# Rotary-table and lambda stages rescheduled into the GLA loop, with their scratch buffers moved to a later SBUF zone

A Trainium2 kernel in raw Bass, reviewed for correctness before it was run.

## The reference

~~~python
import math
import jax, jax.numpy as jnp
from jax import lax
import numpy as np
D_MODEL = 1024
BATCH = 1
SEQ = 1024
DEPTH = 1
CHUNK = 64
Q_BLOCK = 128
D_MIX = D_MODEL
GLA_WIDTH = D_MIX // 2
GLA_HEADS = 4
GLA_DV = GLA_WIDTH // GLA_HEADS
GLA_DK = GLA_DV // 2
GLA_LOWRANK = 16
GLA_TAU = 16.0
DIFF_WIDTH = D_MIX - GLA_WIDTH
DIFF_HEADS = 4
DIFF_DV = DIFF_WIDTH // DIFF_HEADS
DIFF_DQK = DIFF_DV // 2
ROPE_DIM = DIFF_DQK // 4
ROPE_THETA = 500000.0
MEM_LEN = 256
CROSS_HEADS = 4
CROSS_DH = D_MODEL // CROSS_HEADS
EPS = 1e-6
GLA_QK = GLA_HEADS * GLA_DK
DIFF_QK = DIFF_HEADS * 2 * DIFF_DQK
IN_SPLITS = (GLA_QK, GLA_QK, GLA_WIDTH, GLA_WIDTH, GLA_LOWRANK,
             DIFF_QK, DIFF_QK, DIFF_WIDTH, DIFF_WIDTH)
D_IN = 2 * GLA_QK + 2 * GLA_WIDTH + GLA_LOWRANK + 2 * DIFF_QK + 2 * DIFF_WIDTH
kernel_name = "hybrid_gla_diffattn_parallel_heads"
def rmsnorm(x, w):
    xf = x.astype(jnp.float32)
    y = xf * lax.rsqrt(jnp.mean(xf * xf, axis=-1, keepdims=True) + EPS)
    return (y * w.astype(jnp.float32)).astype(x.dtype)
def head_rmsnorm(o, w):
    o = o.astype(jnp.float32)
    return o * lax.rsqrt(jnp.mean(o * o, axis=-1, keepdims=True) + EPS) * w.astype(jnp.float32)
def split_cols(proj):
    outs, start = [], 0
    for width in IN_SPLITS:
        outs.append(proj[..., start:start + width])
        start += width
    return outs
def rope_tables(positions):
    pos = positions.astype(jnp.float32)
    inv_freq = ROPE_THETA ** (-(jnp.arange(0, ROPE_DIM, 2, dtype=jnp.float32) / ROPE_DIM))
    ang = pos[..., None] * inv_freq
    cos = jnp.concatenate([jnp.cos(ang), jnp.cos(ang)], axis=-1)
    sin = jnp.concatenate([jnp.sin(ang), jnp.sin(ang)], axis=-1)
    return cos, sin
def partial_rope(t, cos, sin):
    t = t.astype(jnp.float32)
    rot, rest = t[..., :ROPE_DIM], t[..., ROPE_DIM:]
    half = ROPE_DIM // 2
    r1, r2 = rot[..., :half], rot[..., half:]
    c = cos[:, :, None, None, :]
    s = sin[:, :, None, None, :]
    rotated = rot * c + jnp.concatenate([-r2, r1], axis=-1) * s
    return jnp.concatenate([rotated, rest], axis=-1)
def gla_chunked(q, k, v, g):
    B, S = q.shape[0], q.shape[1]
    N = S // CHUNK
    def to_chunks(t):
        return t.astype(jnp.float32).reshape(B, N, CHUNK, GLA_HEADS, -1).transpose(0, 3, 1, 2, 4)
    q, k, v, g = to_chunks(q), to_chunks(k), to_chunks(v), to_chunks(g)
    q = q * (GLA_DK ** -0.5)
    G = jnp.cumsum(g, axis=3)
    q_dec = q * jnp.exp(G)
    k_inv = k * jnp.exp(-G)
    causal = jnp.tril(jnp.ones((CHUNK, CHUNK), dtype=bool))
    scores = jnp.einsum('bhncd,bhnsd->bhncs', q_dec, k_inv)
    scores = jnp.where(causal, scores, 0.0)
    o_intra = jnp.einsum('bhncs,bhnse->bhnce', scores, v)
    G_last = G[:, :, :, -1:, :]
    kv_chunk = jnp.einsum('bhncd,bhnce->bhnde', k * jnp.exp(G_last - G), v)
    decay = jnp.exp(G_last[:, :, :, 0, :])
    def step(state, inp):
        dec, kv = inp
        return dec[..., None] * state + kv, state
    init = jnp.zeros((B, GLA_HEADS, GLA_DK, GLA_DV), jnp.float32)
    _, states = lax.scan(step, init, (decay.transpose(2, 0, 1, 3), kv_chunk.transpose(2, 0, 1, 3, 4)))
    states = states.transpose(1, 2, 0, 3, 4)
    o_inter = jnp.einsum('bhncd,bhnde->bhnce', q_dec, states)
    o = o_intra + o_inter
    return o.transpose(0, 2, 3, 1, 4).reshape(B, S, GLA_HEADS, GLA_DV)
def diff_attention(q, k, v, lam):
    B, S = q.shape[0], q.shape[1]
    NB = S // Q_BLOCK
    qh = q.astype(jnp.float32).transpose(0, 2, 3, 1, 4)
    kh = k.astype(jnp.float32).transpose(0, 2, 3, 1, 4)
    vh = v.astype(jnp.float32).transpose(0, 2, 1, 3)
    key_chunk = jnp.arange(S) // CHUNK
    q_blocks = qh.reshape(B, DIFF_HEADS, 2, NB, Q_BLOCK, DIFF_DQK).transpose(3, 0, 1, 2, 4, 5)
    scale = DIFF_DQK ** -0.5
    def one_block(args):
        qb, bi = args
        qpos = bi * Q_BLOCK + jnp.arange(Q_BLOCK)
        allowed = key_chunk[None, :] <= (qpos // CHUNK)[:, None]
        s = jnp.einsum('bhmqd,bhmkd->bhmqk', qb, kh) * scale
        s = jnp.where(allowed, s, -jnp.inf)
        p = jax.nn.softmax(s, axis=-1)
        a = p[:, :, 0] - lam * p[:, :, 1]
        return jnp.einsum('bhqk,bhke->bhqe', a, vh)
    o = lax.map(one_block, (q_blocks, jnp.arange(NB)))
    return o.transpose(1, 0, 3, 2, 4).reshape(B, S, DIFF_HEADS, DIFF_DV)
def cross_attention(h, mem_n, w_q, w_kv, w_o):
    B, S, _ = h.shape
    M = mem_n.shape[1]
    q = (h @ w_q).reshape(B, S, CROSS_HEADS, CROSS_DH)
    kv = mem_n @ w_kv
    k = kv[..., :D_MODEL].reshape(B, M, CROSS_HEADS, CROSS_DH)
    v = kv[..., D_MODEL:].reshape(B, M, CROSS_HEADS, CROSS_DH)
    s = jnp.einsum('bqhd,bkhd->bhqk', q, k).astype(jnp.float32) * (CROSS_DH ** -0.5)
    p = jax.nn.softmax(s, axis=-1).astype(v.dtype)
    o = jnp.einsum('bhqk,bkhd->bqhd', p, v).reshape(B, S, D_MODEL)
    return o @ w_o
def setup_inputs(seed: int = 0) -> dict:
    key = jax.random.key(seed)
    ks = jax.random.split(key, 24)
    f32 = jnp.float32
    nrm = lambda k, shape, scale: jax.random.normal(k, shape, f32) * scale
    x = jax.random.normal(ks[0], (BATCH, SEQ, D_MODEL), f32)
    mem = jax.random.normal(ks[1], (BATCH, MEM_LEN, D_MODEL), f32)
    start = jax.random.randint(ks[2], (BATCH, 1), 0, 1024, dtype=jnp.int32)
    positions = (start + jnp.arange(SEQ, dtype=jnp.int32)[None, :]).astype(jnp.int32)
    return {
        "x": x,
        "mem": mem,
        "positions": positions,
        "norm_mix_w": 1.0 + nrm(ks[3], (DEPTH, D_MODEL), 0.02),
        "w_in": nrm(ks[4], (DEPTH, D_MODEL, D_IN), D_MODEL ** -0.5),
        "w_alpha2": nrm(ks[5], (DEPTH, GLA_LOWRANK, GLA_QK), GLA_LOWRANK ** -0.5),
        "b_alpha2": nrm(ks[6], (DEPTH, GLA_QK), 0.1),
        "gla_norm_w": 1.0 + nrm(ks[7], (DEPTH, GLA_DV), 0.02),
        "lam_q1": nrm(ks[8], (DEPTH, DIFF_DQK), 0.1),
        "lam_k1": nrm(ks[9], (DEPTH, DIFF_DQK), 0.1),
        "lam_q2": nrm(ks[10], (DEPTH, DIFF_DQK), 0.1),
        "lam_k2": nrm(ks[11], (DEPTH, DIFF_DQK), 0.1),
        "diff_norm_w": 1.0 + nrm(ks[12], (DEPTH, DIFF_DV), 0.02),
        "w_out": nrm(ks[13], (DEPTH, D_MIX, D_MODEL), D_MIX ** -0.5),
        "norm_cross_w": 1.0 + nrm(ks[14], (DEPTH, D_MODEL), 0.02),
        "norm_mem_w": 1.0 + nrm(ks[15], (DEPTH, D_MODEL), 0.02),
        "w_cq": nrm(ks[16], (DEPTH, D_MODEL, D_MODEL), D_MODEL ** -0.5),
        "w_ckv": nrm(ks[17], (DEPTH, D_MODEL, 2 * D_MODEL), D_MODEL ** -0.5),
        "w_co": nrm(ks[18], (DEPTH, D_MODEL, D_MODEL), D_MODEL ** -0.5),
        "final_norm_w": 1.0 + nrm(ks[19], (D_MODEL,), 0.02),
    }
def reference(x, mem, positions, norm_mix_w, w_in, w_alpha2, b_alpha2, gla_norm_w,
              lam_q1, lam_k1, lam_q2, lam_k2, diff_norm_w, w_out,
              norm_cross_w, norm_mem_w, w_cq, w_ckv, w_co, final_norm_w):
    B, S, _ = x.shape
    f32 = jnp.float32
    cos, sin = rope_tables(positions)
    for l in range(DEPTH):
        h = rmsnorm(x, norm_mix_w[l])
        proj = h @ w_in[l]
        gq, gk, gv, ggate, ga, dq, dk, dv, dgate = split_cols(proj)
        g_logit = (ga @ w_alpha2[l] + b_alpha2[l]).astype(f32)
        g = jax.nn.log_sigmoid(g_logit) / GLA_TAU
        o_gla = gla_chunked(gq.reshape(B, S, GLA_HEADS, GLA_DK),
                            gk.reshape(B, S, GLA_HEADS, GLA_DK),
                            gv.reshape(B, S, GLA_HEADS, GLA_DV),
                            g.reshape(B, S, GLA_HEADS, GLA_DK))
        o_gla = head_rmsnorm(o_gla, gla_norm_w[l]) * jax.nn.silu(
            ggate.astype(f32).reshape(B, S, GLA_HEADS, GLA_DV))
        lam_init = 0.8 - 0.6 * math.exp(-0.3 * l)
        lam = (jnp.exp(jnp.sum(lam_q1[l].astype(f32) * lam_k1[l].astype(f32)))
               - jnp.exp(jnp.sum(lam_q2[l].astype(f32) * lam_k2[l].astype(f32))) + lam_init)
        q = partial_rope(dq.reshape(B, S, DIFF_HEADS, 2, DIFF_DQK), cos, sin)
        k = partial_rope(dk.reshape(B, S, DIFF_HEADS, 2, DIFF_DQK), cos, sin)
        o_diff = diff_attention(q, k, dv.reshape(B, S, DIFF_HEADS, DIFF_DV), lam)
        o_diff = head_rmsnorm(o_diff, diff_norm_w[l]) * (1.0 - lam_init) * jax.nn.silu(
            dgate.astype(f32).reshape(B, S, DIFF_HEADS, DIFF_DV))
        mixed = jnp.concatenate([o_gla.reshape(B, S, GLA_WIDTH),
                                 o_diff.reshape(B, S, DIFF_WIDTH)], axis=-1).astype(x.dtype)
        x = x + mixed @ w_out[l]
        hc = rmsnorm(x, norm_cross_w[l])
        mem_n = rmsnorm(mem, norm_mem_w[l])
        x = x + cross_attention(hc, mem_n, w_cq[l], w_ckv[l], w_co[l])
    return rmsnorm(x, final_norm_w)
_drawn_inputs = setup_inputs
def setup_inputs(seed=0):
    import zlib
    import numpy as np
    out = dict(_drawn_inputs(seed))
    spreads = {}
    factors = {'norm_mix_w': 3.011,
     'b_alpha2': 3.294,
     'gla_norm_w': 7.163,
     'lam_k1': 8.0,
     'lam_q2': 8.0,
     'diff_norm_w': 8.0,
     'norm_cross_w': 8.0,
     'norm_mem_w': 8.0,
     'final_norm_w': 2.838}
    for name, (base, spread) in spreads.items():
        noise = np.random.default_rng([zlib.crc32(name.encode()), seed]).standard_normal(out[name].shape)
        drawn = base * np.exp(spread * noise) if base else spread * noise
        out[name] = __import__('jax').numpy.asarray(drawn.astype(out[name].dtype))
    for name, factor in factors.items():
        out[name] = (out[name] * factor).astype(out[name].dtype)
    return out
~~~

## The kernel before

This version passed the check below.

Parts that the change does not touch are left out, as marked.

~~~python
import math
from contextlib import ExitStack
import numpy as np
from concourse import mybir
F32 = mybir.dt.float32
F32R = mybir.dt.float32r
BF16 = mybir.dt.bfloat16
I32 = mybir.dt.int32
U32 = mybir.dt.uint32
ALU = mybir.AluOpType
ACT = mybir.ActivationFunctionType
AX = mybir.AxisListType
P = 128
S, D, M = 1024, 1024, 256
TT, KT, MT = S // P, D // P, M // P
EPS = 1e-6
CH = 64
GH, GDK, GDV, RANK = 4, 64, 128, 16
DH_N, DQK, DV = 4, 64, 128
XH, XD = 4, 256
ROPE, THETA = 16, 500000.0
LAM_INIT = 0.8 - 0.6 * math.exp(0.0)
NPAIR = GH // 2
NCH = S // CH
GLA_STEPS, DIFF_STEPS = NPAIR * TT, DH_N * TT
NEG = -1e30
C_GQ, C_GK, C_GV, C_GG, C_GA, C_DQ = 0, 256, 512, 1024, 1536, 1552
WC = 512
NW = 13
NRAW = 4
NSTAGE = 4
NV = 11
GROUPS = [("gqk",)] + [("gla", p) for p in range(NPAIR)] + [("diff", h) for h in range(DH_N)]
GROUPS += [("ck", 0), ("ck", 1), ("cv", 0), ("cv", 1), ("out", 0), ("out", 1)]
GROUPS += [("cq", 0), ("cq", 1), ("cq", 0), ("co", 0), ("co", 1), ("cq", 1), ("co", 0), ("co", 1)]
def group_stages():
    use = [[("G0", n, k) for n in range(2) for k in range(KT)]]
    use += [[("proj", p * TT + t) for t in range(TT)] for p in range(NPAIR)]
    use += [[("proj", GLA_STEPS + h * TT + t) for t in range(TT)] for h in range(DH_N)]
    use += [[("K", 4 * g + c) for c in range(4)] for g in range(2)]
    use += [[("V", g, m) for m in range(MT)] for g in range(2)]
    use += [[("X", g, t) for t in range(TT)] for g in range(2)]
    asked = [[[("Q", half, 2 * g + c // 2, c % 2) for c in range(4)] for g in range(2)] for half in range(2)]
    mapped = [[[("C", half, g, t) for t in range(TT // 2)] for g in range(2)] for half in range(2)]
    return use + [*asked[0], asked[1][0], *mapped[0], asked[1][1], *mapped[1]]
def stages():
    def tr(t):
        return [("tr", t, 0), ("tr", t, 1)]
    def normed(t):
        return [("sq", t), ("scale", t)]
    plan = [("zeros",), *normed(0), ("sq", 1), ("scale", 1), *normed(2), *tr(0), ("pos",), ("vec",), ("sq", 3), *tr(1)]
    plan += [("scale", 3), ("const",), *tr(2), ("w", 0), *tr(3), ("w", 1), *normed(4), ("w", 2), *normed(5), ("ga", 0)]
    plan += [("w", 3), *normed(6), ("w", 4), *normed(7), ("G0", 0, 0), ("z", 0), ("gate", 0), ("G0", 0, 1), *tr(4)]
    plan += [("w", 5), ("G0", 0, 2), *tr(5), ("w", 6), ("gsum", 0), ("G0", 0, 3), *tr(6), ("w", 7), ("G0", 0, 4), *tr(7)]
    plan += [("gexp", 0), ("G0", 0, 5), ("gdec", 0), ("ang",), ("w", 8), ("G0", 0, 6), ("w", 9), ("G0", 0, 7), ("w", 10)]
    plan += [("G0e", 0, c) for c in range(4)]
    plan += [("ga", 1), *normed(TT), ("w", 11), ("sin",), ("G0", 1, 0), ("z", 1), ("w", 12), ("gate", 1), ("G0", 1, 1)]
    plan += [*normed(TT + 1), ("rope",), ("G0", 1, 2), *tr(TT), ("w", 13), ("gsum", 1), ("G0", 1, 3), ("w", 14)]
    plan += [("G0", 1, 4), *tr(TT + 1), ("gexp", 1), ("w", 15), ("gdec", 1), ("G0", 1, 5), ("glaprep",), ("qk", 0)]
    plan += [("G0", 1, 6), ("kdT", 0), ("G0", 1, 7)] + [("G0e", 1, c) for c in range(4)]
    plan.append(("proj", 0))
    for s in range(GLA_STEPS):
        if s:
            plan.append(("ovar", s - 1))
        plan.extend([("sc", s), ("kv", s)])
        if s + 1 < GLA_STEPS:
            plan.extend([("qk", s + 1), ("kdT", s + 1)])
        if s:
            plan.append(("ofin", s - 1))
        plan.extend([("proj", s + 1), ("o", s)])
    plan.extend([("ovar", GLA_STEPS - 1), ("proj", GLA_STEPS + 1), ("ofin", GLA_STEPS - 1), ("TQK", 0)])
    def turned_maps(i):
        return [("T", i, g) for g in range(i % TT // 4 + 1)]
    last = DIFF_STEPS - 1
    plan.extend([("S", 0), ("E", 0), ("comb", 0), ("TQK", 1), ("proj", GLA_STEPS + 2)])
    for i in range(last):
        plan.append(("S", i + 1))
        plan.extend([("pvvar", i - 1)] if i else [])
        plan.extend(turned_maps(i))
        if i + 2 < DIFF_STEPS:
            plan.append(("TQK", i + 2))
        plan.extend([("pvfin", i - 1)] if i else [])
        plan.extend([("E", i + 1), ("comb", i + 1)])
        if i + 3 < DIFF_STEPS:
            plan.append(("proj", GLA_STEPS + i + 3))
        if i == last - 2:
            plan.append(("K", 0))
        plan.append(("PV", i))
    plan.extend([("K", 1), ("pvvar", last - 1), *turned_maps(last), ("pvfin", last - 1), ("K", 2), ("PV", last)])
    plan.extend([("pvvar", last), ("pvfin", last), ("Ke", 0)])
    plan.extend([("loadm", 0), ("loadm", 1), ("K", 3), ("Ke", 1), ("Ke", 2), ("Ke", 3)])
    fill = [[("K", c), ("Ke", c)] for c in range(4, 8)] + [[("V", g, m)] for g in range(2) for m in range(MT)]
    for t in range(TT):
        plan.extend(fill[t])
        plan.extend(("MT", t, kk) for kk in range(2))
        if t + 2 < TT:
            plan.append(("loadm", t + 2))
    plan.extend(("loadx", t) for t in range(TT))
    plan.append(("loadw",))
    for t in range(TT):
        plan.append(("X", 0, t))
    for t in range(TT):
        plan.extend([("X", 1, t), ("nsq", t)])
        if 1 <= t <= 4:
            plan.extend(("HT", t - 1, kk) for kk in range(2))
    def query(u, d):
        return ("Q", u // XH, u % XH, d)
    def split(u, d):
        return ("Qe", u // XH, u % XH, d)
    def head(kind, u):
        return (kind, u // XH, u % XH)
    def turned(u):
        return [(*head("PT", u), m) for m in range(MT)]
    def mixed_values(u):
        return [(*head("O", u), d) for d in range(2)]
# ... lines 116 to 140 left out
def with_weights(plan):
    use = group_stages()
    place = {stage: n for n, stage in enumerate(plan)}
    def behind(stage):
        n = place[stage]
        if stage[0] == "proj" and stage[1] > GLA_STEPS:
            while plan[n][0] != "E":
                n += 1
        elif stage[0] == "proj":
            ends = ("o",)
            while n + 1 < len(plan) and not (plan[n][0] in ends and plan[n + 1][0] not in ends):
# ... lines 152 to 156 left out
    for g in range(2, len(use)):
        before = use[g - 1]
        early = NW - KT
        for k in range(KT):
            where = before[(k + 1) * len(before) // (early + 1)] if k < early and len(before) > 4 else (
                before[min(k // 2, len(before) - 2)] if k < early else before[-1])
            if k >= early and where[0] == "proj" and where[1] > GLA_STEPS:
                i = where[1] - GLA_STEPS - 3
                where = ("PV", i) if k == early else ("T", i + 1, (i + 1) % TT // 4)
# ... lines 166 to 169 left out
    for stage in plan:
        out.append(stage)
        out.extend(sorted(after.get(stage, [])))
    order = [stage[1] for stage in out if stage[0] == "w"]
    assert order == sorted(order)
    return out
PLAN = with_weights(stages())
SEEN = {}
NTH = {}
for _stage in PLAN:
    SEEN[_stage[0]] = SEEN.get(_stage[0], 0) + 1
    NTH[_stage] = SEEN[_stage[0]]
def at(kind, *which):
# ... lines 183 to 189 left out
TR = rings({"T", "MT", "HT", "PT"})
PJ = rings({"K", "V", "X", "Q", "O", "C"})
PJ_BANKS = (0, 2, 3, 1)
GROUP_OF = {stage: g for g, use in enumerate(group_stages()) for stage in use}
FIRST_USE = {use[0] for use in group_stages()} | {("Ca", 1, 0, 0)}
LAST_USE = {use[-1] for use in group_stages()}
SPLIT = rings({"Ke", "V", "Qe", "O"})
def late_banks():
# ... lines 198 to 206 left out
    for stage in PLAN:
        if stage[0] == "Ca":
            stage = ("C", *stage[1:])
        if stage in PJ and stage not in before:
            before[stage] = held.get(bank[stage])
            held[bank[stage]] = stage
    return bank, before
LATE_BANK, LATE_BEFORE = late_banks()
# ... lines 215 to 222 left out
def build(nc, a, out):
    with ExitStack() as ctx:
        def sb(name, shape, dt=F32, stack=ctx):
            return stack.enter_context(nc.sbuf_tensor(name, shape, dt))
        def sem(name):
            return ctx.enter_context(nc.semaphore(name))
        bank0 = ctx.enter_context(nc.psum_tensor("bank0", [P, 512], F32))
        bank1 = ctx.enter_context(nc.psum_tensor("bank1", [P, 512], F32))
        wide = ctx.enter_context(nc.psum_tensor("banks2to5", [P, 4, 512], F32))
        last2 = ctx.enter_context(nc.psum_tensor("banks6to7", [P, 2, 512], F32))
# ... lines 233 to 245 left out
        scale_out = sb("scale_out", [P, 2])
        rope_c = sb("rope_c", [P, TT, ROPE])
        rope_s = sb("rope_s", [P, TT, ROPE])
        neg_lam = sb("neg_lam", [P, 1])
        neg_half = sb("neg_half", [P, 4])
# ... lines 251 to 259 left out
        rs_o = sb("rs_o", [P, 2, 2])
        decay = sb("decay", [P, NPAIR, NCH])
        rot_c = sb("rot_c", [P, 4, ROPE])
        rot_s = sb("rot_s", [P, 4, ROPE])
        neg_max = sb("neg_max", [P, 2, 2])
        neg_maxs = sb("neg_maxs", [P, 2, 2])
        exp_sum = sb("exp_sum", [P, 2, 2])
        inv_sum = sb("inv_sum", [P, 1])
        map_ratio = sb("map_ratio", [P, 1])
        eps_sum = sb("eps_sum", [P, 2])
        x_negmax = sb("x_negmax", [P, 4])
        x_negmaxs = sb("x_negmaxs", [P, 4])
        x_sum = sb("x_sum", [P, 4])
        x_inv = sb("x_inv", [P, 4])
        part1 = ExitStack()
        memT_hi = sb("memT_hi", [P, KT, M], F32R, part1)
        memT_lo = sb("memT_lo", [P, KT, M], F32R, part1)
        gate = sb("gate", [P, 512], F32, part1)
        mix_out = sb("mix_out", [P, 512], F32, part1)
        tanh_g = sb("tanh_g", [P, 256], F32, part1)
        o_f = sb("o_f", [P, 2, 2, P], F32, part1)
        pv_f = sb("pv_f", [P, 2, P], F32, part1)
        zone_z = ExitStack()
        q_dec = sb("q_dec", [P, NPAIR, S], F32, zone_z)
        k_inv = sb("k_inv", [P, NPAIR, S], F32, zone_z)
        k_end = sb("k_end", [P, NPAIR, S], F32, zone_z)
        zone_z.close()
        qkT_hi = sb("qkT_hi", [P, 2, S], F32R, part1)
        qkT_lo = sb("qkT_lo", [P, 2, S], F32R, part1)
        prob = sb("prob", [P, 2, S], F32, part1)
        zone_a = ExitStack()
        stage_in = sb("stage_in", [P, NSTAGE, D], F32, zone_a)
        g_u = sb("g_u", [P, NPAIR, 512], F32, zone_a)
        g_l = sb("g_l", [P, NPAIR, 512], F32, zone_a)
        g_keep = sb("g_keep", [P, 512], F32, zone_a)
        ga_raw = sb("ga_raw", [P, KT, RANK], F32, zone_a)
        ga_both = sb("ga_both", [P, KT, P], F32R, zone_a)
        gaT = sb("gaT", [2 * RANK, 512], F32, zone_a)
        wa2 = sb("wa2", [2 * RANK, GH * GDK], F32, zone_a)
        lam_in = sb("lam_in", [P, 4, DQK], F32, zone_a)
        lam_pr = sb("lam_pr", [P, 2, DQK], F32, zone_a)
        lam_s = sb("lam_s", [P, 4], F32, zone_a)
        vec_rows = sb("vec_rows", [28, P], F32, zone_a)
        pos_i = sb("pos_i", [TT, P], I32, zone_a)
        pos_rows = sb("pos_rows", [TT, P], F32, zone_a)
        pos_f = sb("pos_f", [P, TT], F32, zone_a)
        ang = sb("ang", [P, TT, ROPE // 2], F32, zone_a)
        ang_k = sb("ang_k", [P, TT, ROPE // 2], I32, zone_a)
        ang_f = sb("ang_f", [P, TT, ROPE // 2], F32, zone_a)
        ang2 = sb("ang2", [P, 2, TT, ROPE // 2], F32, zone_a)
        ang_w = sb("ang_w", [P, 2, TT, ROPE // 2], F32, zone_a)
        sin2 = sb("sin2", [P, 2, TT, ROPE // 2], F32, zone_a)
        zone_a.close()
        dv2 = sb("dv2", [P, NV, 2, P], F32R, part1)
        qk_tok = sb("qk_tok", [P, 2, 4, DQK], F32, part1)
        zone_b = ExitStack()
        q_hi = sb("q_hi", [P, 2, 4, CH], F32R, zone_b)
        q_lo = sb("q_lo", [P, 2, 4, CH], F32R, zone_b)
        k_hi = sb("k_hi", [P, 2, P], F32R, zone_b)
        k_lo = sb("k_lo", [P, 2, P], F32R, zone_b)
        ke_hi = sb("ke_hi", [P, 2, P], F32R, zone_b)
        ke_lo = sb("ke_lo", [P, 2, P], F32R, zone_b)
        v2 = sb("v2", [P, 2, 2, 256], F32R, zone_b)
        sc_f = sb("sc_f", [P, 2, P], F32, zone_b)
        sc_hi = sb("sc_hi", [P, 2, P], F32R, zone_b)
        sc_lo = sb("sc_lo", [P, 2, P], F32R, zone_b)
        state = sb("state", [P, 2, 256], F32, zone_b)
        st2 = sb("st2", [P, 4, 2, 256], F32R, zone_b)
        zone_b.close()
        prT_hi = sb("prT_hi", [P, TT, P], F32R, part1)
        prT_lo = sb("prT_lo", [P, TT, P], F32R, part1)
        part1.close()
        x_res = sb("x_res", [P, TT, D])
        ck_hi = sb("ck_hi", [P, KT, M], F32R)
        ck_lo = sb("ck_lo", [P, KT, M], F32R)
        cv_hi = sb("cv_hi", [P, MT, D], F32R)
        cv_lo = sb("cv_lo", [P, MT, D], F32R)
        cq_hi = sb("cq_hi", [P, 2, 512], F32R)
        cq_lo = sb("cq_lo", [P, 2, 512], F32R)
        cpT_hi = sb("cpT_hi", [P, MT, 512], F32R)
        cpT_lo = sb("cpT_lo", [P, MT, 512], F32R)
        tile_a = sb("tile_a", [P, D])
        tile_b = sb("tile_b", [P, D])
        mixed = nc.dram_tensor("mixed", (S, D), F32, kind="Internal").ap()
        d_vec = sem("vectors_loaded")
        d_ga = sem("gate_weights_loaded")
        d_lam = sem("lambda_vectors_loaded")
        pos_dve, vec_pe, vec_dve = sem("position_rows"), sem("vectors_turned"), sem("vectors_ready")
        d_stage = [sem(f"input_tile_loaded{j}") for j in range(NSTAGE)]
        d_raw = [sem(f"weight_loaded{j}") for j in range(NRAW)]
        d_mixg = [sem(f"gla_mix_stored{j}") for j in range(2)]
        d_mixd = [sem(f"diff_mix_stored{j}") for j in range(4)]
        d_tile = [sem(f"mixed_tile_loaded{j}") for j in range(2)]
        d_xres = [sem(f"residual_loaded{j}") for j in range(TT)]
        d_fw = sem("final_weights_loaded")
        d_out = sem("out_stored")
        pool_c = sem("pool_consts")
        dve_c = sem("dve_consts")
        act_c = sem("act_consts")
        dve_step = sem("dve_step")
        act_step = sem("act_step")
        sq_sum, var_ok, rs_ok, scaled = sem("in_squares"), sem("in_var"), sem("in_rsqrt"), sem("in_scaled")
        tr_pe, tr_act, tr_dve = sem("inT_pe"), sem("inT_hi"), sem("inT_lo")
        w_act, w_dve, w_used = sem("w_hi_ready"), sem("w_lo_ready"), sem("w_used")
        ga_pe, ga_dve = sem("gaT_pe"), sem("gaT_copied")
        z_pe, z_act, ls_act, gG_dve, gD_dve, ge_act, ge_dve = (sem(n) for n in (
            "gate_logits_pe", "gate_logits_read", "log_term_ready", "gate_cumsum", "gate_to_end",
            "gate_exps", "gate_decay"))
        g0_pe, g0_dve = sem("gqk_pe"), sem("gqk_done")
        prep_dve = sem("gla_zeros")
        qk_act, qk_dve = sem("gla_qk_hi"), sem("gla_qk_lo")
        kd_pe, kd_act, kd_dve = sem("kendT_pe"), sem("kendT_hi"), sem("kendT_lo")
        pj_pe, pj_act, pj_dve = sem("proj_pe"), sem("proj_act"), sem("proj_dve")
        sc_pe, sc_cp, sc_act, sc_dve = sem("gla_scores_pe"), sem("gla_masked"), sem("gla_scores_hi"), sem("gla_scores_lo")
# ... lines 374 to 446 left out
        def _(sp):
# ... lines 448 to 479 left out
            for stage in PLAN:
                kind, *w = stage
                if kind == "tr" and w[1] == 1 and w[0] + NSTAGE < TT + MT:
                    sp.wait_ge(tr_pe, at("tr", w[0], 1))
                    load_input(w[0] + NSTAGE)
                elif kind == "w":
# ... lines 486 to 526 left out
        def _(pool):
# ... lines 528 to 540 left out
            for stage in PLAN:
                kind, *w = stage
                if kind == "sq":
                    c = slice(w[0], w[0] + 1)
                    rsqrt(rs_in[:, c], var_in[:, c], 1, var_ok, at("sq", w[0]), rs_ok)
                elif kind == "o":
                    j = w[0] % 2
# ... lines 548 to 558 left out
        def _(act):
# ... lines 560 to 565 left out
            def square(src, total, sem_done, value):
# ... lines 567 to 570 left out
                squared.append((sem_done, value))
            def copy(dst, src, scale=1.0):
                return act.activation(dst, src, ACT.Copy, scale=scale)
            for stage in PLAN:
                kind, *w = stage
                if kind == "sin":
                    act.wait_ge(dve_c, 3)
                    act.activation(sin2[:, :, :, :], ang2[:, :, :, :], ACT.Sin).then_inc(act_c, 1)
                    act.activation(lam_s[:, 2:4], lam_s[:, 0:2], ACT.Exp).then_inc(act_c, 1)
                elif kind == "sq":
                    t = w[0]
                    act.wait_ge(d_stage[t % NSTAGE], 16 * (t // NSTAGE + 1))
                    square(stage_in[:, t % NSTAGE, :], sq_in[:, t:t + 1], sq_sum, at("sq", t))
                elif kind == "tr":
                    hi, _ = input_dest(*w)
                    act.wait_ge(tr_pe, at(*stage))
                    ps = input_bank(*w).rearrange("p (j c) -> p j c", j=4)
                    copy(hi, ps).then_inc(tr_act, 1)
                elif kind == "w":
# ... lines 590 to 594 left out
                    if n == 7 * KT + 2 * 2 * KT:
                        act.wait_ge(dve_c, 5)
                    _, scale = weight_tile(n)
                    copy(w_hi[:, n % NW, :], w_raw[:, n % NRAW, :],
                         1.0 if scale is None else scale).then_inc(w_act, 1)
                elif kind == "gate":
                    n = w[0]
                    act.wait_ge(z_pe, at("z", n))
# ... lines 603 to 608 left out
                    then_wait(act.activation(g_l[:, :, :], g_u[:, :, :], ACT.Abs))
                    then_wait(act.activation(g_l[:, :, :], g_l[:, :, :], ACT.Exp, scale=-1.0))
                    act.activation(g_l[:, :, :], g_l[:, :, :], ACT.Ln, bias=1.0).then_inc(ls_act, 1)
                elif kind == "gexp":
                    n = w[0]
                    c = slice(512 * n, 512 * n + 512)
                    act.wait_ge(gG_dve, n + 1)
                    act.activation(q_dec[:, :, c], g_l[:, :, :], ACT.Exp, scale=1.0 / 16).then_inc(ge_act, 1)
                    act.activation(k_inv[:, :, c], g_l[:, :, :], ACT.Exp, scale=-1.0 / 16).then_inc(ge_act, 1)
                    act.wait_ge(gD_dve, n + 1)
                    act.activation(k_end[:, :, c], g_u[:, :, :], ACT.Exp, scale=1.0 / 16).then_inc(ge_act, 1)
                elif kind == "qk":
                    s = w[0]
                    p, t = divmod(s, TT)
                    if s == 0:
                        act.wait_ge(prep_dve, 1)
                        act.wait_ge(g0_dve, 4)
                        act.wait_ge(tr_pe, at("tr", TT + 1, 1))
                    if s >= 2:
                        act.wait_ge(o_pe, at("o", s - 2))
                    copy(q_hi[:, s % 2, 0:4:3, :], q_dec[:, p, cols(t)].rearrange("p (j c) -> p j c", j=2))
                    copy(k_hi[:, s % 2, :], k_inv[:, p, cols(t)]).then_inc(qk_act, 1)
                elif kind == "kdT":
# ... lines 632 to 635 left out
                    copy(ke_hi[:, s % 2, :], bank1[:, 0:P]).then_inc(kd_act, 1)
                elif kind == "proj" and w[0] < GLA_STEPS:
                    s = w[0]
                    act.wait_ge(pj_pe, s + 1)
# ... lines 640 to 642 left out
                    if s:
                        act.wait_ge(pj_dve, s)
                    act.activation(tanh_g[:, :], bank0[:, 256:512], ACT.Tanh, scale=0.5).then_inc(pj_act, 1)
                elif kind == "sc":
                    s = w[0]
# ... lines 648 to 658 left out
                elif kind == "o":
                    s = w[0]
                    act.wait_ge(o_sum, s + 1)
                    for hh in range(2):
                        square(o_f[:, s % 2, hh, :], sq_o[:, s % 2, hh:hh + 1], o_act, 2 * s + hh + 1)
                elif kind == "proj":
                    s = w[0]
                    i = s - GLA_STEPS
                    act.wait_ge(pj_pe, s + 1)
                    wait(act, tq_pe, i - 1)
                    copy(qk_tok[:, i % 2, :, ROPE:DQK],
                         bank0[:, 0:256].rearrange("p (j c) -> p j c", j=4)[:, :, ROPE:DQK])
                    wait(act, pv_pe, i - NV + TT)
                    copy(dv2[:, i % NV, 0, :], bank0[:, 256:384])
                    act.wait_ge(pj_dve, s)
                    act.activation(tanh_g[:, 0:P], bank0[:, 384:512], ACT.Tanh, scale=0.5).then_inc(pj_act, 1)
                elif kind == "TQK":
                    i = w[0]
# ... lines 677 to 698 left out
                elif kind == "E":
# ... lines 700 to 704 left out
                    for m in range(2):
                        last = act.activation(
                            prob[:, m, 0:n], wide[:, 2 * m:2 * m + 2, :].rearrange("p j c -> p (j c)")[:, 0:n],
                            ACT.Exp, scale=DQK ** -0.5, bias=neg_maxs[:, i % 2, m:m + 1],
                            accum_out=exp_sum[:, i % 2, m:m + 1])
                    last.then_inc(s_act, 1)
# ... lines 711 to 714 left out
                elif kind in ("Ke", "V", "Qe", "O"):
# ... lines 716 to 723 left out
                    if kind == "Qe" and w[0] + w[1]:
                        prev = ("SC", w[0], w[1] - 1) if w[1] else ("SC", 0, XH - 1)
                        act.wait_ge(x_pe, at(*prev))
                    hi, _, ps, scale = late_job(job)
                    copy(hi, ps, 1.0 if scale is None else scale).then_inc(pr_act, 1)
                elif kind == "nsq":
                    t = w[0]
# ... lines 731 to 733 left out
                elif kind == "soft":
# ... lines 735 to 740 left out
                    for j in range(4):
                        t = 4 * w[0] + j
                        last = act.activation(
                            tile_a[:, M * j:M * j + M], wide[:, 2 + j // 2, M * (j % 2):M * (j % 2) + M],
                            ACT.Exp, scale=rs_x[:, t:t + 1], bias=x_negmaxs[:, j:j + 1],
                            accum_out=x_sum[:, j:j + 1])
                    last.then_inc(x_act, 1)
# ... lines 748 to 752 left out
        def _(dve):
            steps = [0]
            def then_wait(ins):
                steps[0] += 1
                ins.then_inc(dve_step, 1)
                dve.wait_ge(dve_step, steps[0])
            def lo_part(dst, src, hi, scale=None):
                if scale is None:
                    return dve.tensor_tensor(dst, src, hi.bitcast(F32), ALU.subtract)
                return dve.scalar_tensor_tensor(dst, src, scale, hi.bitcast(F32), ALU.mult, ALU.subtract)
            for stage in PLAN:
                kind, *w = stage
                if kind == "zeros":
                    dve.memset(ga_both[:, :, 2 * RANK:P].bitcast(F32), 0.0)
                    dve.memset(row_pick[:, :], 0.0)
# ... lines 768 to 772 left out
                    then_wait(dve.memset(g_keep[:, :].rearrange("p (j c) -> p j c", c=CH)[:, :, 0], 0.0))
                elif kind == "pos":
                    dve.wait_ge(d_vec, 16 * 7)
                    dve.tensor_copy(pos_rows[:, :], pos_i[:, :]).then_inc(pos_dve, 1)
                elif kind == "vec":
                    dve.wait_ge(vec_pe, 1)
                    then_wait(dve.tensor_copy(vecs[:, :], banks[5][:, 0:28]))
                    dve.tensor_copy(pos_f[:, :], banks[5][:, 28:36]).then_inc(vec_dve, 1)
                elif kind == "const":
                    dve.wait_ge(d_ga, 16 * 3)
                    then_wait(dve.tensor_tensor(ga_raw[:, :, :], ga_raw[:, :, :],
# ... lines 784 to 786 left out
                    lo_part(ga_lo, ga_raw[:, :, :], ga_hi).then_inc(dve_c, 1)
                elif kind == "ang":
                    dve.wait_ge(d_lam, 16 * 4)
                    then_wait(dve.tensor_tensor(lam_pr[:, :, :], lam_in[:, 0:4:2, :], lam_in[:, 1:4:2, :], ALU.mult))
                    dve.tensor_reduce(lam_s[:, 0:2], lam_pr[:, :, :], AX.X, ALU.add).then_inc(dve_c, 1)
                    dve.wait_ge(vec_dve, 1)
                    inv = (THETA ** (-np.arange(0, ROPE, 2, dtype=np.float32) / ROPE)).astype(np.float32)
                    for j in range(ROPE // 2):
                        last = dve.tensor_scalar(ang[:, :, j], pos_f[:, :], float(inv[j]), None, ALU.mult)
                    then_wait(last)
                    then_wait(dve.tensor_scalar(ang_k[:, :, :], ang[:, :, :], 1.0 / (2 * math.pi), None, ALU.mult))
                    then_wait(dve.tensor_copy(ang_f[:, :, :], ang_k[:, :, :]))
                    turn1 = 6.28125
                    turn2 = round((2 * math.pi - turn1) * 2 ** 17) / 2 ** 17
                    turn3 = 2 * math.pi - turn1 - turn2
                    for part in (turn1, turn2, turn3):
                        then_wait(dve.scalar_tensor_tensor(ang[:, :, :], ang_f[:, :, :], -part, ang[:, :, :],
                                                           ALU.mult, ALU.add))
                    dve.tensor_scalar(ang2[:, 0, :, :], ang[:, :, :], math.pi / 2, None, ALU.add)
                    then_wait(dve.tensor_copy(ang2[:, 1, :, :], ang[:, :, :]))
                    for op, by in ((ALU.is_gt, math.pi), (ALU.is_lt, -math.pi)):
                        then_wait(dve.tensor_scalar(ang_w[:, :, :, :], ang2[:, :, :, :], by, None, op))
                        then_wait(dve.scalar_tensor_tensor(ang2[:, :, :, :], ang_w[:, :, :, :], -2 * by,
                                                           ang2[:, :, :, :], ALU.mult, ALU.add))
                    dve.tensor_scalar(ang2[:, :, :, :], ang2[:, :, :, :], 3.1415925, -3.1415925,
                                      ALU.min, ALU.max).then_inc(dve_c, 1)
                elif kind == "rope":
                    dve.wait_ge(act_c, 1)
                    h = ROPE // 2
                    dve.tensor_copy(rope_c[:, :, 0:h], sin2[:, 0, :, :])
                    dve.tensor_copy(rope_c[:, :, h:ROPE], sin2[:, 0, :, :])
                    dve.tensor_scalar(rope_s[:, :, 0:h], sin2[:, 1, :, :], -1.0, None, ALU.mult)
                    dve.tensor_copy(rope_s[:, :, h:ROPE], sin2[:, 1, :, :]).then_inc(dve_c, 1)
                    dve.tensor_scalar(scale_out[:, 0:1], nw_head[:, 0:1], 0.5, None, ALU.mult)
                    dve.tensor_scalar(scale_out[:, 1:2], nw_head[:, 1:2], 0.5 * (1.0 - LAM_INIT), None,
                                      ALU.mult).then_inc(dve_c, 1)
                    dve.wait_ge(act_c, 2)
                    then_wait(dve.scalar_tensor_tensor(neg_lam[:, :], lam_s[:, 3:4], -LAM_INIT, lam_s[:, 2:3],
                                                       ALU.add, ALU.subtract))
                elif kind == "sq":
                    t = w[0]
                    dve.wait_ge(sq_sum, at("sq", t))
                    dve.tensor_scalar(var_in[:, t:t + 1], sq_in[:, t:t + 1], 1.0 / D, EPS,
                                      ALU.mult, ALU.add).then_inc(var_ok, 1)
                elif kind == "scale":
                    t = w[0]
                    dve.wait_ge(rs_ok, at("sq", t))
                    dve.tensor_scalar(stage_in[:, t % NSTAGE, :], stage_in[:, t % NSTAGE, :], rs_in[:, t:t + 1], None,
                                      ALU.mult).then_inc(scaled, 1)
                elif kind == "tr":
                    hi, lo = input_dest(*w)
                    dve.wait_ge(tr_act, at(*stage))
                    lo_part(lo, input_bank(*w).rearrange("p (j c) -> p j c", j=4), hi).then_inc(tr_dve, 1)
                elif kind == "w":
                    n = w[0]
                    dve.wait_ge(w_act, n + 1)
                    _, scale = weight_tile(n)
                    lo_part(w_lo[:, n % NW, :], w_raw[:, n % NRAW, :], w_hi[:, n % NW, :],
                            scale).then_inc(w_dve, 1)
                elif kind == "ga":
                    dve.wait_ge(ga_pe, at(*stage))
                    dve.tensor_copy(gaT[:, :], banks[3][0:2 * RANK, :]).then_inc(ga_dve, 1)
                elif kind == "gsum":
# ... lines 850 to 858 left out
                    G = g_l[:, :, :].rearrange("p a (j c) -> p (a j) c", c=CH)
                    dve.tensor_tensor(g_u[:, :, :].rearrange("p a (j c) -> p (a j) c", c=CH),
                                      G[:, :, CH - 1:CH].to_broadcast([P, NCH, CH]), G,
                                      ALU.subtract).then_inc(gD_dve, 1)
                elif kind == "gdec":
                    n = w[0]
                    dve.wait_ge(ge_act, 3 * n + 3)
# ... lines 866 to 881 left out
                elif kind == "glaprep":
                    dve.wait_ge(pool_c, 6)
                    dve.wait_ge(tr_pe, at("tr", TT + 1, 1))
                    dve.wait_ge(tr_act, at("tr", TT + 1, 1))
                    dve.wait_ge(z_pe, 2)
                    dve.wait_ge(ga_pe, 2)
# ... lines 888 to 898 left out
                elif kind == "kdT":
                    s = w[0]
                    dve.wait_ge(kd_act, s + 1)
                    lo_part(ke_lo[:, s % 2, :], bank1[:, 0:P], ke_hi[:, s % 2, :]).then_inc(kd_dve, 1)
                elif kind == "proj" and w[0] < GLA_STEPS:
                    s = w[0]
                    dve.wait_ge(pj_act, s + 1)
                    lo_part(v2[:, s % 2, 1, :], bank0[:, 0:256], v2[:, s % 2, 0, :])
                    wait(dve, of_dve, s - 1)
                    dve.scalar_tensor_tensor(gate[:, 256 * (s % 2):256 * (s % 2) + 256], tanh_g[:, :], 1.0,
                                             bank0[:, 256:512], ALU.add, ALU.mult).then_inc(pj_dve, 1)
                elif kind == "sc":
# ... lines 911 to 945 left out
                elif kind == "ofin":
# ... lines 947 to 951 left out
                    for hh in range(2):
                        c = slice(256 * j + P * hh, 256 * j + P * hh + P)
                        last = dve.scalar_tensor_tensor(mix_out[:, c], o_f[:, j, hh, :],
                                                        rs_o[:, j, hh:hh + 1], gate[:, c], ALU.mult, ALU.mult)
                    last.then_inc(of_dve, 1)
                elif kind == "proj":
                    s = w[0]
                    i = s - GLA_STEPS
# ... lines 960 to 965 left out
                    wait(dve, pf_dve, i - 3)
                    dve.scalar_tensor_tensor(gate[:, P * (i % 4):P * (i % 4) + P], tanh_g[:, 0:P], 1.0,
                                             bank0[:, 384:512], ALU.add, ALU.mult)
                    ps = bank0[:, 0:256].rearrange("p (j c) -> p j c", j=4)
                    rot = qk_tok[:, i % 2, :, 0:ROPE]
                    h = ROPE // 2
                    cs, sn = (x[:, t, :].unsqueeze(1).to_broadcast([P, 4, ROPE]) for x in (rope_c, rope_s))
                    wait(dve, tq_pe, i - 1)
                    dve.tensor_tensor(rot_s[:, :, 0:h], ps[:, :, h:ROPE], sn[:, :, 0:h], ALU.mult)
                    dve.tensor_tensor(rot_s[:, :, h:ROPE], ps[:, :, 0:h], sn[:, :, h:ROPE], ALU.mult)
                    then_wait(dve.tensor_tensor(rot_c[:, :, :], ps[:, :, 0:ROPE], cs, ALU.mult))
                    dve.tensor_tensor(rot, rot_c[:, :, :], rot_s[:, :, :], ALU.add).then_inc(pj_dve, 1)
                elif kind == "TQK":
# ... lines 979 to 1026 left out
                elif kind in ("Ke", "V", "Qe", "O"):
                    job = (kind[0], *w) if kind in ("Ke", "Qe") else stage
                    hi, lo, ps, scale = late_job(job)
                    dve.wait_ge(pr_act, SPLIT[stage] + 1)
                    lo_part(lo, ps, hi, scale).then_inc(pr_dve, 1)
                elif kind in ("X", "C"):
                    g, t = w[-2], w[-1] + (4 * w[0] if kind == "C" else 0)
# ... lines 1034 to 1067 left out
        def _(pe):
# ... lines 1069 to 1107 left out
            for stage in PLAN:
# ... lines 1109 to 1115 left out
                elif kind == "tr":
                    t, kk = w
                    pe.wait_ge(scaled, at("scale", t))
                    wait(pe, tr_dve, at(*stage) - 4)
                    if t % 2 and t > 3:
# ... lines 1121 to 1125 left out
                elif kind == "ga":
                    n = w[0]
                    pe.wait_ge(dve_c, 1)
                    pe.wait_ge(tr_dve, at("tr", 4 * n + 3, 1))
                    wait(pe, z_act, n)
                    c = slice(512 * n, 512 * n + 512)
# ... lines 1132 to 1141 left out
                elif kind == "G0":
                    n, k = w
                    t = slice(512 * n, 512 * n + 512)
                    if k == 0:
                        pe.wait_ge(tr_dve, at("tr", 4 * n + 3, 1))
                    if n == 0:
                        pe.wait_ge(w_dve, k + 1)
# ... lines 1149 to 1160 left out
                elif kind == "kdT":
                    s = w[0]
                    p, t = divmod(s, TT)
                    if s == 0:
                        pe.wait_ge(g0_dve, 4)
                        pe.wait_ge(tr_dve, at("tr", TT, 1))
                    wait(pe, kd_dve, s)
                    pe.transpose(bank1[:, 0:P], k_end[:, p, cols(t)], ident[:, :]).then_inc(kd_pe, 1)
                elif kind == "proj":
                    s = w[0]
                    wait(pe, pj_dve, s)
                    if s == 0:
                        pe.wait_ge(tr_dve, at("tr", TT + 1, 1))
                    last = project(stage, bank0[:, :], activations(cols(s % TT)),
                                   lambda k, slot: (w_hi[:, slot, :], w_lo[:, slot, :]))
# ... lines 1176 to 1362 left out
NAMES = ["x", "mem", "positions", "norm_mix_w", "w_in", "w_alpha2", "b_alpha2", "gla_norm_w", "lam_q1", "lam_k1",
         "lam_q2", "lam_k2", "diff_norm_w", "w_out", "norm_cross_w", "norm_mem_w", "w_cq", "w_ckv", "w_co",
         "final_norm_w"]
def kernel(**inputs):
# ... lines 1367 to 1370 left out
    for name in NAMES:
        array = np.ascontiguousarray(inputs[name])
        arrays[f"in_{name}"] = array
        args[name] = nc.dram_tensor(f"in_{name}", array.shape, mybir.dt.from_np(array.dtype),
                                    kind="ExternalInput").ap()
    out = nc.dram_tensor("out", (1, S, D), F32, kind="ExternalOutput").ap()
# ... lines 1377 to 1380 left out
~~~

## The change

The change takes the rotary angle, sine and table stages (`ang`, `sin`, `rope`) out of the crowded opening of the kernel. It spreads them over GLA steps 2, 4 and 6, where the tables are still ready long before the differential heads use them. The position and angle scratch must now live longer, so `pos_f` through `sin2` move from `zone_a` to the end of `zone_b`, behind `st2`. The `pos`, `vec` and `const` stages also shift slightly later, so that the first input tiles are transposed sooner.

~~~diff
--- before.py
+++ after.py
@@ -47,28 +47,29 @@
     def tr(t):
         return [("tr", t, 0), ("tr", t, 1)]
     def normed(t):
         return [("sq", t), ("scale", t)]
-    plan = [("zeros",), *normed(0), ("sq", 1), ("scale", 1), *normed(2), *tr(0), ("pos",), ("vec",), ("sq", 3), *tr(1)]
-    plan += [("scale", 3), ("const",), *tr(2), ("w", 0), *tr(3), ("w", 1), *normed(4), ("w", 2), *normed(5), ("ga", 0)]
+    plan = [("zeros",), *normed(0), ("sq", 1), ("scale", 1), *normed(2), *tr(0), ("sq", 3), *tr(1)]
+    plan += [("pos",), ("scale", 3), *tr(2), ("vec",), ("w", 0), ("const",), *tr(3), ("w", 1), *normed(4), ("w", 2), *normed(5), ("ga", 0)]
     plan += [("w", 3), *normed(6), ("w", 4), *normed(7), ("G0", 0, 0), ("z", 0), ("gate", 0), ("G0", 0, 1), *tr(4)]
     plan += [("w", 5), ("G0", 0, 2), *tr(5), ("w", 6), ("gsum", 0), ("G0", 0, 3), *tr(6), ("w", 7), ("G0", 0, 4), *tr(7)]
-    plan += [("gexp", 0), ("G0", 0, 5), ("gdec", 0), ("ang",), ("w", 8), ("G0", 0, 6), ("w", 9), ("G0", 0, 7), ("w", 10)]
+    plan += [("gexp", 0), ("G0", 0, 5), ("gdec", 0), ("w", 8), ("G0", 0, 6), ("w", 9), ("G0", 0, 7), ("w", 10)]
     plan += [("G0e", 0, c) for c in range(4)]
-    plan += [("ga", 1), *normed(TT), ("w", 11), ("sin",), ("G0", 1, 0), ("z", 1), ("w", 12), ("gate", 1), ("G0", 1, 1)]
-    plan += [*normed(TT + 1), ("rope",), ("G0", 1, 2), *tr(TT), ("w", 13), ("gsum", 1), ("G0", 1, 3), ("w", 14)]
+    plan += [("ga", 1), *normed(TT), ("w", 11), ("G0", 1, 0), ("z", 1), ("w", 12), ("gate", 1), ("G0", 1, 1)]
+    plan += [*normed(TT + 1), ("G0", 1, 2), *tr(TT), ("w", 13), ("gsum", 1), ("G0", 1, 3), ("w", 14)]
     plan += [("G0", 1, 4), *tr(TT + 1), ("gexp", 1), ("w", 15), ("gdec", 1), ("G0", 1, 5), ("glaprep",), ("qk", 0)]
     plan += [("G0", 1, 6), ("kdT", 0), ("G0", 1, 7)] + [("G0e", 1, c) for c in range(4)]
     plan.append(("proj", 0))
+    rotary = {2: [("ang",)], 4: [("sin",)], 6: [("rope",)]}
     for s in range(GLA_STEPS):
         if s:
             plan.append(("ovar", s - 1))
         plan.extend([("sc", s), ("kv", s)])
         if s + 1 < GLA_STEPS:
             plan.extend([("qk", s + 1), ("kdT", s + 1)])
         if s:
             plan.append(("ofin", s - 1))
-        plan.extend([("proj", s + 1), ("o", s)])
+        plan.extend([("proj", s + 1), *rotary.get(s, []), ("o", s)])
     plan.extend([("ovar", GLA_STEPS - 1), ("proj", GLA_STEPS + 1), ("ofin", GLA_STEPS - 1), ("TQK", 0)])
     def turned_maps(i):
         return [("T", i, g) for g in range(i % TT // 4 + 1)]
     last = DIFF_STEPS - 1
@@ -301,15 +302,8 @@
         lam_s = sb("lam_s", [P, 4], F32, zone_a)
         vec_rows = sb("vec_rows", [28, P], F32, zone_a)
         pos_i = sb("pos_i", [TT, P], I32, zone_a)
         pos_rows = sb("pos_rows", [TT, P], F32, zone_a)
-        pos_f = sb("pos_f", [P, TT], F32, zone_a)
-        ang = sb("ang", [P, TT, ROPE // 2], F32, zone_a)
-        ang_k = sb("ang_k", [P, TT, ROPE // 2], I32, zone_a)
-        ang_f = sb("ang_f", [P, TT, ROPE // 2], F32, zone_a)
-        ang2 = sb("ang2", [P, 2, TT, ROPE // 2], F32, zone_a)
-        ang_w = sb("ang_w", [P, 2, TT, ROPE // 2], F32, zone_a)
-        sin2 = sb("sin2", [P, 2, TT, ROPE // 2], F32, zone_a)
         zone_a.close()
         dv2 = sb("dv2", [P, NV, 2, P], F32R, part1)
         qk_tok = sb("qk_tok", [P, 2, 4, DQK], F32, part1)
         zone_b = ExitStack()
@@ -324,8 +318,15 @@
         sc_hi = sb("sc_hi", [P, 2, P], F32R, zone_b)
         sc_lo = sb("sc_lo", [P, 2, P], F32R, zone_b)
         state = sb("state", [P, 2, 256], F32, zone_b)
         st2 = sb("st2", [P, 4, 2, 256], F32R, zone_b)
+        pos_f = sb("pos_f", [P, TT], F32, zone_b)
+        ang = sb("ang", [P, TT, ROPE // 2], F32, zone_b)
+        ang_k = sb("ang_k", [P, TT, ROPE // 2], I32, zone_b)
+        ang_f = sb("ang_f", [P, TT, ROPE // 2], F32, zone_b)
+        ang2 = sb("ang2", [P, 2, TT, ROPE // 2], F32, zone_b)
+        ang_w = sb("ang_w", [P, 2, TT, ROPE // 2], F32, zone_b)
+        sin2 = sb("sin2", [P, 2, TT, ROPE // 2], F32, zone_b)
         zone_b.close()
         prT_hi = sb("prT_hi", [P, TT, P], F32R, part1)
         prT_lo = sb("prT_lo", [P, TT, P], F32R, part1)
         part1.close()
~~~

## The check

The check is the build for the chip, then a run in the instruction-level simulator with its race detector on. The run must end, and the outputs must be finite and agree with the reference within bounds. The ways it can end:

A. it passes
B. a data race: two accesses to the same memory (SBUF, PSUM or DRAM) that nothing orders, a PSUM bank conflict among them
C. a semaphore race: a wait that different increments can meet, or an increment or clear that is not ordered with a wait and can change what the wait sees
D. deadlock or hang: instructions wait on each other for ever, whether the build finds the cycle, the simulator stops, or the run times out
E. NaN or inf turns up in an output or on the way
F. wrong values: finite, but they differ from the reference by more than the check allows
G. a read of memory that was never written or still holds another tile's data, or an access out of bounds
H. the build refuses the kernel: no space, an operand or instruction that the hardware rules do not allow, or a check of the builder such as low-precision accumulation
I. the chip stops the program with an error

## The review, before the run

**Highest risk: lifetimes across the two zones.** `zone_a` closes before `dv2`, `qk_tok` and `zone_b` are allocated, so they reuse its bytes. The moved stages touch more than the moved buffers. `ang` still reads `lam_in` and writes `lam_pr` and `lam_s[:, 0:2]`. `sin` reads and writes `lam_s`, and `rope` reads `lam_s[:, 2:4]`. All three tensors remain in `zone_a`.

Offsets per partition from the zone base:
- `stage_in` ends at 16384, `g_u`/`g_l` at 24576, `g_keep` at 26624, `ga_raw` at 27136, `ga_both` at 31232, `gaT` at 33280 and `wa2` at 34304.
- `lam_in` is 34304–35328, `lam_pr` 35328–35840, and `lam_s` starts at 35840.
- On the other side, `dv2` takes 11264 and `qk_tok` 2048, so `zone_b` starts at 13312.
- `q_hi`/`q_lo` end at 17408, the `k_*`/`ke_*` tiles at 21504, `v2` at 25600, the `sc_*` tiles at 28672 and `state` at 30720.
- `st2` is 30720–38912.

All three lambda tensors therefore lie inside `st2`, across the end of slot 1 and in slot 2. Small alignment padding does not change that. The moved tensors start at 38912, past both `st2` and the shortened `zone_a`, so they are clean.

**What ordered this before.** DVE ran `ang`, with `dve.wait_ge(d_lam, 16 * 4)`, and `rope`, with `dve.wait_ge(act_c, 2)`, ahead of `glaprep`. The lambda DMAs had landed and every lambda access was over before the first `st2` write.

Now the only `d_lam` wait shown is in `ang`, after `kv` 0, 1 and 2. Four slots of running state will have covered slots 1 and 2 by then. The visible `glaprep` waits (`pool_c`, `tr_pe`, `tr_act`, `z_pe`, `ga_pe`) do not include `d_lam`. The DMA write of `lam_in` and the GLA writes of `st2` therefore have no ordering edge through `d_lam`. The Trainium skill's page "DMA: Bandwidth & Descriptors" says that only the full semaphore count shows the data has landed. An early issue does not order it.

A second doubtful pair is `sin` at step 4. ACT waits for `dve_c` 3 and touches `lam_s`, which is `st2[:, 2, 1, 0:4]`. If slots rotate by chunk, `kv` 4 writes slots 1 and 2. ACT's last visible wait on DVE is `pj_dve` ≥ 5, which is `proj` 4, before `kv` 4. The DVE low-part write and the ACT access would be unordered.

**Values, if no race is reported.** `ang` would multiply state remnants instead of the lambda vectors, and `lam_pr` would overwrite state awaiting a GLA matmul. If `kv` 6 rewrites slot 2, `rope` would read state remnants for `neg_lam`. The output would be wrong.

**Checked and found safe.**
- `dve_c` still counts 1 (`const`), 2 and 3 (`ang`), 4 and 5 (`rope`). ACT's wait for 5 is at weight tile 88, the first `out` tile, well after step 6.
- `act_c` 1 and 2 come from `sin` at step 4 and are awaited by `rope` at step 6, so there is no cycle.
- `pos` follows `tr(1)` and `vec` follows `tr(2)` on every engine. `const` still precedes `ga` 0, which waits for `dve_c` 1.
- `pos_f` is written in `vec` and read in `ang`, with nothing overlapping it between.
- `rope_c`, `rope_s`, `neg_lam` and `scale_out` are permanent and first used after `rope` at step 6.
- `prT_hi`/`prT_lo` occupy 13312–21504, clear of the angle scratch.
- Bank 5 for `vec` is read by DVE before the weight splits that release G0. The hidden `input_bank` is assumed not to use it.

**Space.** `zone_b` now ends at 41248, where `zone_a` used to end near 39744. The first part totals about 90400 bytes against about 90112 for the second, so the peak grows by some 288 bytes. A refusal is possible but unlikely.

**Least trusted place:** `lam_in`, `lam_pr` and `lam_s` left in `zone_a` while `ang`, `sin` and `rope` run among live `st2` writes.

A 3%, B 68%, C 1%, D 4%, E 2%, F 16%, G 2%, H 3%, I 1%.

Forecast: B.

## The result

The version read memory that it had not written, or went out of bounds.

~~~text
RuntimeError: Attempt to read data for sbuf tensor lam_in (id: 65) accessed memory that's potentially conflicting with
  - st2 (line 227, 
~~~

## The repair

A later version passed the same check. Against the failing version:

~~~diff
--- before.py
+++ after.py
@@ -291,21 +291,18 @@
         zone_a = ExitStack()
         stage_in = sb("stage_in", [P, NSTAGE, D], F32, zone_a)
         g_u = sb("g_u", [P, NPAIR, 512], F32, zone_a)
         g_l = sb("g_l", [P, NPAIR, 512], F32, zone_a)
         g_keep = sb("g_keep", [P, 512], F32, zone_a)
         ga_raw = sb("ga_raw", [P, KT, RANK], F32, zone_a)
         ga_both = sb("ga_both", [P, KT, P], F32R, zone_a)
         gaT = sb("gaT", [2 * RANK, 512], F32, zone_a)
         wa2 = sb("wa2", [2 * RANK, GH * GDK], F32, zone_a)
-        lam_in = sb("lam_in", [P, 4, DQK], F32, zone_a)
-        lam_pr = sb("lam_pr", [P, 2, DQK], F32, zone_a)
-        lam_s = sb("lam_s", [P, 4], F32, zone_a)
         vec_rows = sb("vec_rows", [28, P], F32, zone_a)
         pos_i = sb("pos_i", [TT, P], I32, zone_a)
         pos_rows = sb("pos_rows", [TT, P], F32, zone_a)
         zone_a.close()
         dv2 = sb("dv2", [P, NV, 2, P], F32R, part1)
         qk_tok = sb("qk_tok", [P, 2, 4, DQK], F32, part1)
         zone_b = ExitStack()
         q_hi = sb("q_hi", [P, 2, 4, CH], F32R, zone_b)
         q_lo = sb("q_lo", [P, 2, 4, CH], F32R, zone_b)
@@ -320,18 +317,21 @@
         state = sb("state", [P, 2, 256], F32, zone_b)
         st2 = sb("st2", [P, 4, 2, 256], F32R, zone_b)
         pos_f = sb("pos_f", [P, TT], F32, zone_b)
         ang = sb("ang", [P, TT, ROPE // 2], F32, zone_b)
         ang_k = sb("ang_k", [P, TT, ROPE // 2], I32, zone_b)
         ang_f = sb("ang_f", [P, TT, ROPE // 2], F32, zone_b)
         ang2 = sb("ang2", [P, 2, TT, ROPE // 2], F32, zone_b)
         ang_w = sb("ang_w", [P, 2, TT, ROPE // 2], F32, zone_b)
         sin2 = sb("sin2", [P, 2, TT, ROPE // 2], F32, zone_b)
+        lam_in = sb("lam_in", [P, 4, DQK], F32, zone_b)
+        lam_pr = sb("lam_pr", [P, 2, DQK], F32, zone_b)
+        lam_s = sb("lam_s", [P, 4], F32, zone_b)
         zone_b.close()
         prT_hi = sb("prT_hi", [P, TT, P], F32R, part1)
         prT_lo = sb("prT_lo", [P, TT, P], F32R, part1)
         part1.close()
         x_res = sb("x_res", [P, TT, D])
         ck_hi = sb("ck_hi", [P, KT, M], F32R)
         ck_lo = sb("ck_lo", [P, KT, M], F32R)
         cv_hi = sb("cv_hi", [P, MT, D], F32R)
         cv_lo = sb("cv_lo", [P, MT, D], F32R)
~~~

## Which parts matter

Each of these was run through the same check:

- only the part of the repair at lines 329 to 329 (from `zone_b.close()`) of the failing version: was refused by the build ("ValueError: Tensor name 'lam_in' already used (TensorDebugInfo(tensor_name='lam_in', format='NHC', shape=VecI64([128, 4, 64]))) /   line 1382, in kernel: build(nc, args, out) /   line 329, in build: lam_in = sb("lam_in", [P, 4, DQK], F32, zone_b)")

## Why

**The fault.** The change moves the stages `ang`, `sin` and `rope` but moves only part of the memory they use. `pos_f` through `sin2` go to `zone_b`. `lam_in`, `lam_pr` and `lam_s` stay in `zone_a`, whose bytes `zone_a.close()` hands to `dv2`, `qk_tok` and `zone_b`.

**The arithmetic, in bytes per partition from the start of `zone_a`, without padding.**
- `wa2` ends at 34304. `lam_in` is 34304–35328, `lam_pr` is 35328–35840 and `lam_s` is 35840–35856.
- `dv2` (11264) and `qk_tok` (2048) put the start of `zone_b` at 13312. Its tensors up to `state` end at 30720, so `st2` is 30720–38912.
- Each of the four `st2` slots is 2048 bytes. `lam_in` lies over the end of slot 1 and the start of slot 2. `lam_pr` and `lam_s` lie inside slot 2.

**The order.** In the old plan `ang`, `sin` and `rope` all stood before `glaprep` and before the GLA steps. The lambda tensors were finished with before `st2` came into use.

In the failing plan, `rotary = {2: [("ang",)], 4: [("sin",)], 6: [("rope",)]}` puts `ang` behind `glaprep` and behind `kv` 0, 1 and 2. Its first instruction after the `d_lam` wait reads `lam_in[:, 0:4:2, :]` and `lam_in[:, 1:4:2, :]`. By then the bytes are in use as `st2`. The simulator says so: "Attempt to read data for sbuf tensor lam_in (id: 65) accessed memory that's potentially conflicting with", followed by `st2`. Line 227 of the failing version is the `return` of the helper `sb`, so it points at the allocation and not at a write.

The same mistake waits behind it. `ang` writes `lam_pr` and `lam_s[:, 0:2]`, `sin` reads and writes `lam_s`, and `rope` reads `lam_s`, all over slot 2. The run stopped before any of these could be reported.

**The repair.** It removes three `sb` lines from `zone_a` and adds the same three after `sin2` in `zone_b`. The lambda tensors then start at 41248. That is past `st2`, past the angle scratch, and past the shortened `zone_a`, which ends at 35840. It is also clear of `prT_hi` and `prT_lo` (13312–21504).

The plan is left as it was, so the late stages were not wrong in themselves. The overlap in memory is gone, which makes this a cure and not a silenced check.

Every changed line belongs to the cure. The run of the added lines alone was refused with "Tensor name 'lam_in' already used", so it says nothing about memory. It shows only that the addition needs the removal with it. The removal alone was not run; the name `lam_in` would then be undefined in the code as shown.

**Not settled.** The writers of `st2` are in lines left out. Which write took the bytes of `lam_in`, whether in `glaprep` or in a GLA step, is therefore not shown. Nor is it shown what ordered the DMA loading `lam_in` against those writes; the message reports a refused read and no race. Two other cures look possible and were not run: allocating the three tensors in `ctx`, or putting the lambda work back before `glaprep`.

## On a chip

Probably real harm: by the address arithmetic of the code, `ang` would compute lambda from whatever `st2` holds there and write `lam_pr` and `lam_s` into slot 2 of `st2`, giving wrong numbers. This rests on the allocation order and the plan; the `st2` writers are left out and nothing was run on a chip.

## The review in hindsight

The review named the cause and chose another letter. Its deciding step was to list what the moved stages touch besides the moved buffers, and then to place `lam_in`, `lam_pr` and `lam_s` inside `st2` by offset. It also named exactly those tensors as the least trusted place.

The step to the letter rested on "The DMA write of `lam_in` and the GLA writes of `st2` therefore have no ordering edge through `d_lam`." That was inferred from the `glaprep` waits in view, which show only that no `d_lam` wait orders the two; both writes had executed before the refused read, and no race between them was reported. The plan already pointed to a fault that needs no missing edge. `ang` stands behind `glaprep` and three `kv` stages, so if those write the overlapping slots, as the review itself expected, its read of `lam_in` comes too late even with perfect synchronisation.

The section "Values, if no race is reported" assumed that such a read would be let through and yield "state remnants". The simulator refuses a read like this one, by a VectorE instruction, of bytes that another tensor has taken over, so G deserved far more than 2%.

## What to carry to other kernels

When a stage moves later, list every tensor it reads or writes, scratch and inputs included, and check that each allocation zone outlives the new position. A shared stage name such as `ang` can cover unrelated work, here the lambda product beside the rotary angles. Compute the byte ranges of the closed zone against the tensors allocated after it. If the planned order alone puts a read after the bytes were taken over, weigh a refused read as a likely outcome beside a race; here it was the failure that the run reported.
